# A change to a kernel

A Trainium2 kernel in Tile. Each change is traced through the code before it is run; then its result is given, and at the end why.

## The inputs

From the reference program:

~~~python
D_MODEL = 1024
BATCH = 1
SEQ = 1024
DEPTH = 2
GRID_W = 64
CTX_LEN = 256
HEAD = 64
D_RWKV = D_MODEL // 2
H_RWKV = D_RWKV // HEAD
D_CONV = D_MODEL // 4
D_FOUR = D_MODEL - D_RWKV - D_CONV
FOUR_GROUP = 64
G_FOUR = D_FOUR // FOUR_GROUP
LORA_W = 64
LORA_A = 64
LORA_G = 128
D_RWKV_IN = 3 * D_RWKV + 2 * LORA_W + 2 * LORA_A + LORA_G
RWKV_SPLITS = (D_RWKV, 2 * D_RWKV, 3 * D_RWKV, 3 * D_RWKV + LORA_W, 3 * D_RWKV + 2 * LORA_W,
               3 * D_RWKV + 2 * LORA_W + LORA_A, 3 * D_RWKV + 2 * LORA_W + 2 * LORA_A)
D_IN = D_RWKV_IN + 3 * D_CONV + D_FOUR
CONV_W = 3
N_GROUPS = 4
EXPERTS_PER_GROUP = 8
N_EXPERTS = N_GROUPS * EXPERTS_PER_GROUP
TOP_K = 2
D_EXPERT = D_MODEL // 2
MOE_BLOCK = 128
RMS_EPS = 1e-6
GN_EPS = 64e-5
kernel_name = "hybrid_rwkv7_shortconv_fourier_hmoe_dit"
_drawn_inputs = setup_inputs
def setup_inputs(seed: int = 0) -> dict:
    key = jax.random.key(seed)
    k = jax.random.split(key, 32)
    f32 = jnp.float32
    L, D = DEPTH, D_MODEL
    def nrm(i, shape, s):
        return jax.random.normal(k[i], shape, f32) * s
    return {
        "x": nrm(0, (BATCH, SEQ, D), 1.0),
        "c": nrm(1, (BATCH, D), 1.0),
        "ctx": nrm(2, (BATCH, CTX_LEN, D), 1.0),
        "c_ctx": nrm(3, (D,), 1.0),
        "ada_w": nrm(4, (L, D, 6 * D), 0.5 * D ** -0.5),
        "ada_b": nrm(5, (L, 6 * D), 0.02),
        "norm1_g": 1.0 + nrm(6, (L, D), 0.05),
        "norm2_g": 1.0 + nrm(7, (L, D), 0.05),
        "w_in": nrm(8, (L, D, D_IN), D ** -0.5),
        "mu_shift": jax.random.uniform(k[9], (L, D_RWKV_IN), f32),
        "decay_w0": jax.random.uniform(k[10], (L, 2, D_RWKV), f32, -6.0, -1.0),
        "decay_w2": nrm(11, (L, 2, LORA_W, D_RWKV), 0.5 * LORA_W ** -0.5),
        "iclr_a0": nrm(12, (L, 2, D_RWKV), 0.1),
        "iclr_a2": nrm(13, (L, 2, LORA_A, D_RWKV), 0.5 * LORA_A ** -0.5),
        "gate_g2": nrm(14, (L, LORA_G, D_RWKV), LORA_G ** -0.5),
        "k_k": 0.85 + nrm(15, (L, D_RWKV), 0.05),
        "k_a": 1.0 + nrm(16, (L, D_RWKV), 0.05),
        "r_k": nrm(17, (L, H_RWKV, HEAD), 0.1),
        "gn_w": 1.0 + nrm(18, (L, D_RWKV), 0.05),
        "gn_b": nrm(19, (L, D_RWKV), 0.02),
        "conv_w": nrm(20, (L, CONV_W, D_CONV), 0.5),
        "conv_gain": 1.0 + nrm(21, (L, D_CONV), 0.05),
        "four_gain": 1.0 + nrm(22, (L, D_FOUR), 0.05),
        "w_out": nrm(23, (L, D, D), D ** -0.5),
        "router_g_w": nrm(24, (L, D, N_GROUPS), D ** -0.5),
        "router_g_b": nrm(25, (L, N_GROUPS), 0.01),
        "router_e_w": nrm(26, (L, D, N_EXPERTS), D ** -0.5),
        "router_e_b": nrm(27, (L, N_EXPERTS), 0.01),
        "exp_gate": nrm(28, (L, N_EXPERTS, D, D_EXPERT), D ** -0.5),
        "exp_up": nrm(29, (L, N_EXPERTS, D, D_EXPERT), D ** -0.5),
        "exp_down": nrm(30, (L, N_EXPERTS, D_EXPERT, D), D_EXPERT ** -0.5),
        "final_g": 1.0 + nrm(31, (D,), 0.05),
    }
def setup_inputs(seed=0):
    import zlib
    import numpy as np
    out = dict(_drawn_inputs(seed))
    spreads = {}
    factors = {'decay_w2': 4.782,
     'iclr_a0': 5.141,
     'k_a': 2.698,
     'gn_w': 4.719,
     'gn_b': 7.865,
     'conv_gain': 3.537,
     'four_gain': 3.595,
     'router_g_b': 20.278,
     'router_e_b': 21.201,
     'norm2_g': 2.686}
    for name, (base, spread) in spreads.items():
        noise = np.random.default_rng([zlib.crc32(name.encode()), seed]).standard_normal(out[name].shape)
        drawn = base * np.exp(spread * noise) if base else spread * noise
        out[name] = __import__('jax').numpy.asarray(drawn.astype(out[name].dtype))
    for name, factor in factors.items():
        out[name] = (out[name] * factor).astype(out[name].dtype)
    return out
~~~

## The kernel

This version passes the check below. Parts that the changes do not touch are left out, as marked.

~~~python
import math
import numpy as np
from contextlib import contextmanager, nullcontext
import concourse.bass as bass
import concourse.tile as tile
import concourse.bacc as bacc
from concourse import mybir
F32 = mybir.dt.float32
F32R = mybir.dt.float32r
I32 = mybir.dt.int32
U32 = mybir.dt.uint32
AF = mybir.ActivationFunctionType
OP = mybir.AluOpType
# ... lines 14 to 16 left out
P = 128
D = 1024
L = 1024
LC = 256
T = L + LC
NT = T // P
# ... lines 23 to 28 left out
C = 64
NCH = T // C
# ... lines 31 to 42 left out
HT, HC = T // 2, NCH // 2
# ... lines 44 to 47 left out
for _n, _w in (("g1", 8), ("mu", 15), ("w0", 8), ("a0", 8), ("kk", 4), ("ka", 4), ("rk", 4), ("gnw", 4),
# ... lines 49 to 52 left out
class Pace:
    def __init__(self, tc):
        self.tc, self.points, self.left, self.later, self.last = tc, [], 0.0, [], None
        self.open = False
    HOLD = 1e9
    def go(self):
        if self.cost == self.HOLD:
            self.left = 0.0
# ... lines 61 to 64 left out
    def point(self, mm, weight):
        self.points.append((mm.ins, weight))
# ... lines 67 to 80 left out
    def feed(self, n):
        points, self.points = self.points, []
        total = sum(w for _, w in points)
        for ins, w in points:
            self.left += w * n / total
            first = True
            while self.cost is not None and self.left > self.cost / 2:
                self.left -= self.cost
                self.one(self.tc.issue_after(ins) if first else nullcontext())
                first = False
    def free(self, n=1e9, until=None):
# ... lines 92 to 94 left out
class K:
    def __init__(self, tc, a):
        self.tc, self.nc, self.a = tc, tc.nc, a
    def vec(self, n, i=0, w=None):
        o, ww = VOFF[n]
        return self.vt[:, o + i:o + i + (w or 1)]
# ... lines 101 to 105 left out
        return self.sp.tile(shape, dt, name="hl", bufs=NH)
# ... lines 107 to 122 left out
        before = {}
# ... lines 124 to 130 left out
    def split(self, hi, lo, src, eng=None):
        nc = self.nc
        nc.scalar.activation(hi, src, AF.Copy)
        (eng or nc.vector).tensor_tensor(lo, src, hi.bitcast(F32), op=OP.subtract)
    def consts(self, pool):
        nc, a = self.nc, self.a
        self.ident = pool.tile([P, P], F32, name="ident")
        nc.sync.dma_start(self.ident, a["ident"])
# ... lines 139 to 166 left out
    def ada(self, cols, wt, bt, ps, dst=None):
        nc, a = self.nc, self.a
        st = {}
        part = [slice(32 * q, 32 * q + 2) for q in range(2 * len(cols))]
        half = [(l, slice(c0 + q * 512, c0 + (q + 1) * 512)) for l, c0 in cols for q in range(2)]
        def loads(k):
            ws = []
            for l, c0 in cols:
                ws.append(wt())
                nc.sync.dma_start(ws[-1], a["ada_w"][l, k * P:(k + 1) * P, c0:c0 + 1024])
            if k == KD - 1:
                st["b"] = bt()
                for p, (l, cs) in zip(part, half):
                    nc.sync.dma_start(st["b"][p, :], a["ada_b"][l, cs][None, :].to_broadcast([2, 512]))
            return ws
        def work(k, ws):
            if k == 0:
                st["ps"] = ps()
            for q, p in enumerate(part):
                nc.tensor.matmul(st["ps"][p, :], self.cc[:, k, :], ws[q // 2][:, q % 2 * 512:q % 2 * 512 + 512],
                                 start=(k == 0), stop=(k == KD - 1))
# ... lines 188 to 190 left out
            for q, (p, (l, cs)) in enumerate(zip(part, half)):
                nc.vector.tensor_tensor(b[p, :], st["ps"][p, :], b[p, :], op=OP.add)
                if dst is None:
# ... lines 194 to 196 left out
                for j in range(4):
                    nc.tensor.matmul(pt[:, 2 * j:2 * j + 2], b[p, j * P:(j + 1) * P], self.ident[p, p], start=True,
                                     stop=True)
                nc.vector.tensor_copy(dst[:, 4 * q:4 * q + 4].rearrange("p q s -> p (q s)"), pt[:, :8])
        return [(lambda k=k: loads(k), lambda ws, k=k: work(k, ws)) for k in range(KD)]
    def norm_tile(self, xt, sp, n=D):
# ... lines 203 to 207 left out
        nc.scalar.activation(sd, ss, AF.Sqrt, bias=self.eps[:, 0:1], scale=1.0 / n)
        r = sp.tile([P, 1], F32, name="nrm_r")
        nc.vector.reciprocal(r, sd)
        return r
    def begin(self, l):
        tc, nc = self.tc, self.nc
        self.hp = tc.alloc_tile_pool(name="hp", bufs=1, reuse_waits="tile")
        self.hh = self.hp.tile([P, KD, T], F32R, name="hh")
        self.hl_ = self.hp.tile([P, KD, T], F32R, name="hl")
        self.n1 = tc.alloc_tile_pool(name="n1", bufs=2, reuse_waits="tile")
        self.n1p = tc.alloc_tile_pool(name="n1p", bufs=2, space=PSUM, reuse_waits="tile")
        self.am = self.n1.tile([P, 8, 2], F32, name="am", bufs=1)
        self.vt = self.vts[l]
        self.pre = {}
    def begun(self):
        self.n1p.release()
        self.n1.release()
    def weights(self, l, j):
        hp = self.hp
        wr = hp.tile([P, KD, P], F32, name="wr")
        self.nc.sync.dma_start(wr, self.a["w_in"][l, j])
        wh = hp.tile([P, KD, P], F32R, name="wh", bufs=2)
        wl = hp.tile([P, KD, P], F32R, name="wl", bufs=2)
        self.split(wh, wl, wr)
        return wh, wl
    def scales(self):
        nc = self.nc
        nc.vector.scalar_tensor_tensor(self.am, self.mc[:, 8:16], 1.0,
                                       self.vec("g1", 0, 8)[:, :, None].to_broadcast([P, 8, 2]),
                                       op0=OP.add, op1=OP.mult)
    def norm1(self, t0, xs):
        nc = self.nc
        n, w = len(xs), 1 if t0 < 2 else 0
        for k in range(KD):
            ps = self.n1p.tile([P, 512], F32, name="n1ps", bufs=4)
            for i, xn in enumerate(xs):
                nc.tensor.transpose(ps[:, i * P:(i + 1) * P], xn[:, k * P:(k + 1) * P], self.ident)
            hf = self.n1.tile([P, 512], F32, name="hf", bufs=3)
            if k % 2:
                nc.scalar.activation(hf[:, :n * P], ps[:, :n * P], AF.Identity, bias=self.mc[:, k, w:w + 1],
                                     scale=self.am[:, k, w:w + 1])
            else:
                nc.vector.tensor_scalar(hf[:, :n * P], ps[:, :n * P], self.am[:, k, w:w + 1],
                                        self.mc[:, k, w:w + 1], op0=OP.mult, op1=OP.add)
            sl = slice(t0 * P, (t0 + n) * P)
            self.split(self.hh[:, k, sl], self.hl_[:, k, sl], hf[:, :n * P], nc.gpsimd if k % 4 == 3 else None)
    def start(self, x):
        nc, tc = self.nc, self.tc
        self.begin(0)
        wp = tc.alloc_tile_pool(name="ad", bufs=2, side="right", reuse_waits="tile")
        pp = tc.alloc_tile_pool(name="adp", bufs=1, space=PSUM, reuse_waits="tile")
        w_a = lambda: wp.tile([P, 1024], F32, name="w", bufs=10)
        p_a = lambda: pp.tile([P, 512], F32, name="ps", bufs=2)
        b_a = lambda: wp.tile([P, 512], F32, name="b", bufs=2)
        mc = self.ada([(0, 0), (0, D)], w_a, b_a, p_a, self.mc)
        xs = []
        for t in range(NT):
            xt = wp.tile([P, D], F32, name="xt", bufs=NT)
            nc.sync.dma_start(xt, x[t * P:(t + 1) * P, :])
            r = self.norm_tile(xt, wp)
            nc.vector.tensor_scalar(xt, xt, r, None, op0=OP.mult)
            xs.append(xt)
            if t == 1:
                for loads, work in mc:
                    work(loads())
                self.scales()
        for j in (12, 13):
            self.pre[j] = self.weights(0, j)
        for t0, n in ((0, 2), (2, 4), (6, 4)):
            self.norm1(t0, xs[t0:t0 + n])
        for p in (pp, wp):
            p.release()
        self.begun()
    def inproj(self, l, last):
        nc, tc, a = self.nc, self.tc, self.a
        t0_, ns = (2, 1) if last else (0, 2)
        tl = slice(t0_ * P, T)
        hh, hl = self.hh, self.hl_
        sp = tc.alloc_tile_pool(name="ip", bufs=1, reuse_waits="tile")
        un = tc.alloc_tile_pool(name="un", bufs=1, side="right", reuse_waits="tile")
        pp = tc.alloc_tile_pool(name="ipp", bufs=1, space=PSUM, reuse_waits="tile")
        qp = tc.alloc_tile_pool(name="ipq", bufs=1, space=PSUM, reuse_waits="tile")
        up = tc.alloc_tile_pool(name="unp", bufs=1, space=PSUM, side="right", reuse_waits="tile")
# ... lines 291 to 298 stand in the diff
        rst = un.tile([P, HT], F32, name="rst")
        nc.vector.memset(rst, 1.0)
        nc.vector.memset(rst.rearrange("q (u t) -> q u t", t=C)[:, :, 0:1], 0.0)
        msk = un.tile([P, 2, 2, P], F32, name="msk")
        nc.sync.dma_start(msk, a["amask"])
        w2 = un.tile([P, 512], F32, name="w2")
        a2 = un.tile([P, 512], F32, name="a2")
        nc.sync.dma_start(w2, a["decay_w2"][l])
        nc.sync.dma_start(a2, a["iclr_a2"][l])
        zs = sp.tile([P, T], F32, name="zs")
        nc.gpsimd.memset(zs, 0.0)
        bk_ = [up, 2]
        def bank():
            return bk_[0].tile([P, 1024], F32, name="ps1", bufs=bk_[1])
        def project(j, use, ctx=True):
            wh, wl = self.pre.pop(j) if j in self.pre else self.weights(l, j)
            for c0, n in NCK if ctx else NCK[1:]:
                ps = None
                for k in range(KD):
                    for i, (w, h) in enumerate(((wh, hh), (wh, hl), (wl, hh))):
                        with (yield n / 512):
                            if ps is None:
                                ps = pp.tile([P, 512], F32, name="pb", bufs=2)
                                pace.open = True
                            mm = nc.tensor.matmul(ps[:, :n], w[:, k, :], h[:, k, c0:c0 + n], start=(k == 0 and i == 0),
                                                  stop=(k == KD - 1 and i == 2))
                        pace.last = mm.ins
                use(ps[:, :n], slice(c0, c0 + n))
                pace.open = False
                between()
        tags = ["X", "X", "gt", "zt", "ar", "bk"]
        def w_a():
            tags.append(tags.pop(0))
            return un.tile([P, D], F32, name=tags[-1], bufs=2 if tags[-1] == "X" else 1)
        adas, loaded = [], []
        for c0 in (2 * D, 4 * D):
            adas += self.ada([(l, c0), (l, c0 + D)], w_a, lambda: un.tile([P, 512], F32, name="kd", bufs=2),
                             lambda: qp.tile([P, 512], F32, name="pq"))
        def between():
            while adas and len(loaded) < 3:
                loads, work = adas.pop(0)
                loaded.append((work, loads()))
            if loaded:
                work, ws = loaded.pop(0)
                work(ws)
        def evac(new):
            dst = []
            def use(ps, sl):
                if not dst:
                    dst.append(new())
                nc.scalar.activation(dst[0][:, sl], ps, AF.Copy)
            return dst, use
        def times(dst):
            return lambda ps, sl: nc.vector.tensor_tensor(dst[:, sl], dst[:, sl], ps, op=OP.mult)
        def shifted(j, name, bufs=1, ctx=True):
            dst, use = evac(lambda: (un if name == "la" else sp).tile([P, T], F32, name=name, bufs=bufs))
            yield from project(j, use, ctx)
            z = dst[0]
            zl = z[:, LC:].rearrange("p (r c) -> p r c", c=64)
            sl = zs[:, LC:].rearrange("p (r c) -> p r c", c=64)
            nc.sync.dma_start(sl[0:P:4, :, 1:], zl[0:P:4, :, :-1])
            nc.sync.dma_start(sl[1:P:4, :, :-1], zl[1:P:4, :, 1:])
            nc.sync.dma_start(zs[2:P:4, LC + 64:], z[2:P:4, LC:T - 64])
            nc.sync.dma_start(zs[3:P:4, LC:T - 64], z[3:P:4, LC + 64:])
            if ctx:
                nc.sync.dma_start(zs[0:P:2, 1:LC], z[0:P:2, :LC - 1])
                nc.sync.dma_start(zs[1:P:2, :LC - 1], z[1:P:2, 1:LC])
            else:
                nc.gpsimd.memset(z[:, :LC], 0.0)
            ts = slice(0, T) if ctx else slice(LC, T)
            nc.scalar.activation(z[:, ts], z[:, ts], AF.Copy, scale=om[:, j:j + 1])
            nc.vector.scalar_tensor_tensor(z[:, ts], zs[:, ts], self.vec("mu", j), z[:, ts], op0=OP.mult, op1=OP.add)
            return z
        def norms(p, k):
            sq = sp.tile([P, T], F32, name="v")
            nc.scalar.activation(sq, k, AF.Square, scale=self.vec("kk", p))
            def late():
                ps = qp.tile([P, 512], F32, name="pl")
                for t in range(NT):
                    with pace.after() if t == 0 else nullcontext():
                        nc.tensor.matmul(ps[:, 2 * t:2 * t + 2], sq[:, t * P:(t + 1) * P], self.hsel2, start=True,
                                         stop=True)
                inv = sp.tile([P, NT, 2], F32, name="inv", bufs=2)
                invf = inv.rearrange("q t e -> q (t e)")
                nc.scalar.activation(invf, ps[:, :2 * NT], AF.Sqrt)
                nc.vector.tensor_scalar(invf, invf, 1e-12, None, op0=OP.max)
                nc.vector.reciprocal(invf, invf)
                invs.append(inv)
# ... lines 387 to 397 stand in the diff
        cv = lambda t, hf: t[:, hf * HT:(hf + 1) * HT].rearrange("q (c t) -> q c t", t=C)
        flat = lambda v: v.rearrange("q c t -> q (c t)")
        def gates(p, hf, d, lw, la):
            t0 = hf * HT
            hs = slice(64 * d, 64 * d + 64)
            sg = un.tile([P, HC, C], F32, name="sg")
            aa = un.tile([P, HC, C], F32, name="aa")
            for i, (w, src, dst) in enumerate(((w2, lw, sg), (a2, la, aa))):
                ps = bank().rearrange("q (h t) -> q h t", h=2)[:, :, :320]
                for q in range(2):
                    mm = nc.tensor.matmul(ps[:, q], w[hs, p * P:(p + 1) * P],
                                          src[hs, t0 + 320 * q:t0 + 320 * (q + 1)], start=True, stop=True)
# ... lines 410 to 416 stand in the diff
            Ei = un.tile([P, HC, C], F32, name="Ei")
            nc.scalar.activation(E, sg, AF.Exp, scale=-CC)
            nc.scalar.activation(Ei, sg, AF.Exp, scale=CC)
            return aa, E, Ei
        def factors(p, hf, d, r, k, kk, g, kds):
            aa, E, Ei = g
            rev = slice(None, None, -1) if d else slice(None)
# ... lines 424 to 440 stand in the diff
            else:
                nc.vector.tensor_tensor(ar[:, 0, :, 1:], kk[:, :, C - 2::-1], E[:, :, :0:-1], op=OP.mult)
# ... lines 443 to 455 stand in the diff
                ps = bank().rearrange("q (e c s t) -> q e c s t", e=2, s=2, t=C)
# ... lines 457 to 463 stand in the diff
                    mv = msk[:, d, e].rearrange("q (s t) -> q s t", s=2)
                    nc.vector.tensor_tensor(Xs[e][:, :, c0:c0 + n].rearrange("q s c t -> q c s t"), ps[:, e, :n],
                                            mv[:, None].to_broadcast([P, n, 2, C]), op=OP.mult)
            for e in range(2):
                h, o = half(e), half(1 - e)
                X = Xs[e]
                sn = "q s (n c) t -> q (s n) (c t)"
                for v, rows in ((ar[h], h), (X[o], o)):
                    nc.sync.dma_start(self.rlD[d][e][img, rows, p, :].rearrange("m q x -> q m x"),
                                      v.rearrange(sn, c=2))
                nc.sync.dma_start(self.abD[d][hf * 5:hf * 5 + 5, h, 1, p, :].rearrange("n q x -> q n x"),
                                  X[h, 1].rearrange("q (n c) t -> q n (c t)", c=2))
                m = (2 * place[p, hf, d] + e) * HC
                nc.sync.dma_start(self.mats(self.gD, m, HC), X[h, 0])
# ... lines 478 to 485 stand in the diff
                ch = slice(hf * HC + c0, hf * HC + c0 + n)
                nc.sync.dma_start(self.btD[d][ch, :, p, :].rearrange("c q x -> q c x"), bt[:, :n])
        def inverse(u0, n, eng, new=None):
            j0, n = u0 * 4 * HC, n * 4 * HC
            if new is None:
                gt, tmp = (un.tile([P, w], F32, name=name)[:n] for w, name in ((1024, "gt"), (256, "tmp")))
            else:
                gt = new()[:n]
                gt, tmp = gt[:, :1024], gt[:, 1024:1280]
            gt = gt.rearrange("q (i a) -> q i a", a=32)
            nc.sync.dma_start(gt, self.diag(self.gD, j0, n))
            nc.gpsimd.memset(gt.rearrange("q s t -> q (s t)")[:, 0:1024:33], 1.0)
            for j in range(30, 0, -1):
                w = 31 - j
                tv = tmp[:, :j * w].rearrange("q (i a) -> q i a", a=w)
                eng.tensor_tensor(tv, gt[:, 0:j, j:j + 1].to_broadcast([n, j, w]),
                                  gt[:, j:j + 1, j + 1:32].to_broadcast([n, j, w]), op=OP.mult)
                eng.tensor_tensor(gt[:, 0:j, j + 1:32], gt[:, 0:j, j + 1:32], tv, op=OP.add)
            def finish():
                if new is None:
                    xt = un.tile([P, 32, 32], F32, name="zt")[:n]
                    nc.scalar.activation(xt, gt.rearrange("q i a -> q a i"), AF.Copy)
                    nc.sync.dma_start(self.diag(self.gD, j0, n), gt)
                else:
                    xs = [qp.tile([P, 512], F32, name=name)[:n].rearrange("q (a i) -> q a i", i=32)
                          for name in ("pq", "pl")]
                    for x, sl in zip(xs, (slice(0, 16), slice(16, 32))):
                        nc.scalar.activation(x, gt[:, :, sl].rearrange("q i a -> q a i"), AF.Copy)
                    nc.sync.dma_start(self.diag(self.gD, j0, n), gt)
                    xt = gt
                    for x, sl in zip(xs, (slice(0, 16), slice(16, 32))):
                        nc.scalar.activation(xt[:, sl], x, AF.Copy)
                nc.sync.dma_start(self.diag(self.xD, j0, n), xt)
            return finish
        def merge(u, new, bank="pq"):
            p, hf, d = places[u]
            mt = new()
            AM = mt[:, :HC * C].rearrange("q (u t) -> q u t", t=C)
            XP = mt[:, HC * C:HC * C + HC * 32].rearrange("q (u t) -> q u t", t=32)
            ro = [(slice(64 * e, 64 * e + 32), slice(64 * e + 32, 64 * e + 64)) for e in range(2)]
            lo, hi = slice(0, 32), slice(32, 64)
            for e, (r, o) in enumerate(ro):
                m = (2 * u + e) * HC
                nc.sync.dma_start(AM[64 * e:64 * e + 64], self.mats(self.gD, m, HC))
                nc.sync.dma_start(XP[r], self.mats(self.xD, m, HC)[lo, :, lo])
            def work(ctx):
                for st in range(2):
                    pq = qp.tile([P, 512], F32, name=bank)[:, :HC * 32].rearrange("q (u t) -> q u t", t=32)
                    for c in range(HC):
                        for r, o in ro:
                            with ctx:
                                if st == 0:
                                    mm = nc.tensor.matmul(pq[o, c, :], AM[r, c, hi], XP[r, c, :], start=True, stop=True)
                                else:
                                    mm = nc.tensor.matmul(pq[r, c, :], XP[o, c, :], AM[o, c, hi], start=True, stop=True)
                            ctx = nullcontext()
                    pace.point(mm, W_MERGE)
                    for e, (r, o) in enumerate(ro):
                        if st == 0:
                            nc.scalar.activation(XP[o], pq[o], AF.Copy)
                        else:
                            nc.scalar.activation(AM[r, :, hi], pq[r], AF.Copy)
                nc.sync.dma_start(self.abD[d][hf * 5:hf * 5 + 5, :, 0, p, :].rearrange("n q x -> q n x"),
                                  AM.rearrange("q (n c) t -> q n (c t)", c=2))
            return work
        def values(p):
            zo = yield from shifted(8 + p, "v")
            nc.sync.dma_start(self.vT[p], zo)
            def late():
                for t0 in range(0, NT, 4):
                    n = min(4, NT - t0)
                    ps = qp.tile([P, 512], F32, name="pl").rearrange("q (t e d) -> q t e d", e=2, d=C)
                    for t in range(n):
                        with pace.after() if t == 0 else nullcontext():
                            nc.tensor.transpose(ps[:, t].rearrange("q e d -> q (e d)"),
                                                zo[:, (t0 + t) * P:(t0 + t + 1) * P], self.ident)
                    vt = un.tile([P, 4, 2, C], F32, name="bt", bufs=2)
                    nc.scalar.activation(vt[:, :n], ps[:, :n], AF.Copy)
                    for e in range(2):
                        nc.sync.dma_start(self.vE[e][t0 * P:(t0 + n) * P, p * C:(p + 1) * C].rearrange(
                            "(t q) d -> q t d", q=P), vt[:, :n, e, :])
            pace.defer(Q_LATE, late)
        def conv(i):
            dst, use = evac(lambda: sp.tile([P, T], F32, name="r", bufs=2))
            yield from project(17 + i, use, not last)
            z = dst[0]
            yield from project(19 + i, times(z), not last)
            y = sp.tile([P, T], F32, name="k", bufs=2)
            nc.vector.tensor_scalar(y[:, tl], z[:, tl], self.vec("cw", 2 + i), None, op0=OP.mult)
            for s0, n in SEG[1:] if last else SEG:
                nc.vector.scalar_tensor_tensor(y[:, s0 + 1:s0 + n], z[:, s0:s0 + n - 1], self.vec("cw", i),
                                               y[:, s0 + 1:s0 + n], op0=OP.mult, op1=OP.add)
                nc.vector.scalar_tensor_tensor(y[:, s0:s0 + n - 1], z[:, s0 + 1:s0 + n], self.vec("cw", 4 + i),
# ... lines 579 to 587 left out
        def conv_norm(ys):
            ys, sq = zip(*ys)
            yield from pause(Q_NORM[0])
            ps = bank()
# ... lines 592 to 595 left out
            inv = sp.tile([P, NT, 2], F32, name="inv", bufs=2).rearrange("q t e -> q (t e)")[:, t0_:NT]
            nc.scalar.activation(inv, ps[:, t0_:NT], AF.Sqrt, bias=self.eps[:, 0:1], scale=1.0 / 256)
            nc.vector.reciprocal(inv, inv)
            yield from pause(Q_NORM[1])
            for c0 in range(t0_, NT, 5):
                n = min(5, NT - c0)
                ps = bank()
                for t in range(n):
                    nc.tensor.matmul(ps[:, t * P:(t + 1) * P], inv[:, c0 - t0_ + t:c0 - t0_ + t + 1].to_broadcast([P, P]),
                                     self.ident, start=True, stop=True)
                sl = slice(c0 * P, (c0 + n) * P)
                for i in range(2):
                    nc.vector.scalar_tensor_tensor(ys[i][:, sl], ys[i][:, sl], self.vec("cg", i), ps[:, :n * P],
# ... lines 609 to 611 left out
        def spill(i):
            dst, use = evac(lambda: sp.tile([P, T], F32, name="v"))
            yield from project(21 + i, use, not last)
            nc.sync.dma_start(self.fD[i][:, tl], dst[0][:, tl])
        def fourier(i):
# ... lines 617 to 631 left out
            for t0 in range(0, nt, 4):
                ps = bank()
# ... lines 634 to 638 left out
                nc.scalar.activation(xc[:, t0:t0 + n].rearrange("q t s c -> q (t s c)"), ps[:, :256 * n], AF.Copy)
            nc.sync.dma_start(self.xcD[:, :nt, :, i * P:(i + 1) * P].rearrange("q t s c -> q (t s) c"),
                              xc[:, :nt].rearrange("q t s c -> q (t s) c"))
            ps = bank()
# ... lines 643 to 645 left out
            nc.scalar.activation(xe[:, :ns].rearrange("q s c -> q (s c)"), ps[0:1, :P * ns], AF.Copy)
# ... lines 647 to 679 left out
        units = [(p, hf, d) for p in range(2) for hf in range(2) for d in range(2)]
# ... lines 681 to 685 left out
        pace.free(until=lambda: rks and invs)
        pace.free(Q_FIRST[last])
        zt = lambda: un.tile([P, 1024], F32, name="zt")
        x2 = lambda: un.tile([P, 1024], F32, name="X", bufs=2)
        by_l = lambda: sp.tile([P, T], F32, name="lw")
        prev, merging = None, None
        for u, (p, hf, d) in enumerate(units):
# ... lines 693 to 696 left out
            g = gates(p, hf, d, *lw)
            if prev is not None:
                attn(*prev)
            if u % 2 == 0:
                kk, kds = heads(p, hf, rks[p][1], invs[p]), []
            prev = (p, hf, d) + factors(p, hf, d, *rks[p], kk, g, kds)
# ... lines 703 to 713 left out
        mg = [merge(9 + i, new, ("pq", "pl")[i % 2]) for i, new in enumerate((x2, x2, lambda: un.tile([P, 1024], F32, name="bk")))]
# ... lines 715 to 721 left out
        un.release()
# ... lines 723 to 743 left out
    def fourier2(self, last, sp, pp):
# ... lines 745 to 759 left out
        def finish(ps_u, v, m, n=2):
            d = sp.tile([P, 2, 256], F32, name="fd", bufs=2)
            if v is None:
                nc.scalar.activation(d[:m, :n].rearrange("q s c -> q (s c)"), ps_u, AF.Copy)
            else:
                nc.scalar.activation(d[:m, 1], ps_u, AF.Copy)
# ... lines 766 to 772 left out
            nc.scalar.activation(r[:m, :n], ss[:m, :n], AF.Sqrt, bias=self.eps[:m, 0:1], scale=1.0 / 256)
            nc.vector.reciprocal(r[:m, :n], r[:m, :n])
            for i in range(n):
                nc.scalar.activation(d[:m, i], d[:m, i], AF.Copy, scale=r[:m, i:i + 1])
            return d
        def middle(_):
# ... lines 779 to 791 left out
            for i in range(2):
                nc.vector.tensor_scalar(mid[:, :ns, i], ps[:, :ns, i], self.vec("fg", i), None, op0=OP.mult)
# ... lines 794 to 799 left out
        def rows(s, lt, dt):
# ... lines 801 to 815 left out
            for q in range(2):
                for i in range(2):
                    nc.tensor.transpose(pt[:, q, i], d[:, q, i * P:(i + 1) * P], self.ident)
            last = lt == n - 1
            lo = 1 if lt == 0 else 0
            w = P - lo
            fz = self.ld([P, 2, 2, P + 1], F32)
            for i in range(2):
                nc.vector.tensor_scalar(fz[:, 0, i, :P], pt[:, 0, i], self.vec("fg", i), None, op0=OP.mult)
                rv = pt[:, 1, i, P - 1:0:-1] if lo else pt[:, 1, i, ::-1]
                nc.vector.tensor_scalar(fz[:, 1, i, 1:1 + w], rv, self.vec("fg", i), None, op0=OP.mult)
# ... lines 827 to 852 left out
        return bass.AP(tensor=t.tensor, offset=t.offset + m * U_, ap=[[C, C], [U_, n], [1, C]])
    @staticmethod
    def diag(t, b, n):
        return bass.AP(tensor=t.tensor, offset=t.offset + b * Q, ap=[[Q, n], [C, 32], [1, 32]])
    def scan(self, l, last):
        nc, a = self.nc, self.a
        sp, pp = self.sc, self.scp
# ... lines 860 to 865 left out
        def half(e):
            return slice(64 * e, 64 * e + 64)
        def load(d, n):
# ... lines 869 to 871 left out
            for e in range(2):
                RL = ld([P, 2, 4, 2, C], F32)
# ... lines 874 to 877 left out
            AB = ld([P, 2, 4, 2, C], F32)
            nc.sync.dma_start(AB.rearrange("q s p c t -> q (s p c t)"), self.abD[d][hg].rearrange("q s p x -> q (s p x)"))
            ABs[d, n] = AB
            BT = ld([P, 2, 4, 2, C], F32)
# ... lines 882 to 887 left out
        def values(d, n):
            VS = self.st([P, 2, 2, 4, C], F32)
            VSs[d, n] = VS
            t0 = 2 * seq[d][n] * C
            for e in range(2):
                nc.sync.dma_start(VS[half(1 - e), :, e].rearrange("q c p d -> q c (p d)"),
                                  self.vE[e][t0:t0 + 2 * C, :].rearrange("(c q) d -> q c d", q=C))
        def step(d, n, i):
            RL, BT, AB = RLs[d, n], BTs[d, n], ABs[d, n]
# ... lines 897 to 899 left out
            VS = VSs[d, n]
            RS = pp.tile([P, 2, 4, C], F32, name="pR", bufs=2)
            YU = pp.tile([P, 2, 4, C], F32, name="pU", bufs=2)
            for p in range(4):
                for e in range(2):
                    mm = nc.tensor.matmul(RS[half(e), 0, p, :], RL[e][:, 0, p, c, :], VS[:, c, e, p, :],
                                          start=(p == 0), stop=True, skip_group_check=True)
            if read:
                for p in range(4):
                    for e in range(2):
                        mm = nc.tensor.matmul(YU[half(e), 0, p, :], RL[e][:, 1, p, c, :], VS[:, c, e, p, :],
                                              start=(p == 0), stop=False, skip_group_check=True)
            self.pace.point(mm, W_SCAN[0])
            RH = sp.tile([P, 4, C], F32, name="RH", bufs=2)
            nc.scalar.activation(RH, RS[:, 0], AF.Copy)
            for p in range(4):
                for e in range(2):
                    h = half(e)
                    mm = nc.tensor.matmul(YU[h, 1, p, :], AB[h, 0, p, c, :], RH[h, p, :],
                                          start=(p == 0 and not read), stop=True, skip_group_check=True)
            self.pace.point(mm, W_SCAN[1])
            for e in range(2):
                nc.scalar.activation(VS[half(e), c, e], YU[half(e), 1], AF.Copy, scale=-1.0)
            nxt = (n, order(d)[1]) if i == 0 else (n + 1, order(d)[0]) if n < 9 else None
            if nxt is not None:
                for p in range(4):
                    for e in range(2):
                        mm = nc.tensor.matmul(RS[half(e), 1, p, :], BT[:, c, p, e, :], VS[:, c, e, p, :],
                                              start=False, stop=True, skip_group_check=True)
                self.pace.point(mm, W_SCAN[2])
# ... lines 930 to 932 left out
                nc.vector.tensor_tensor(ST[d], tm, self.wc[d][:, :, ch:ch + 1].to_broadcast([P, 4, C]), op=OP.mult)
                nc.vector.tensor_copy(VN[half(0), nxt[1], 0], ST[d][half(0)])
                nc.scalar.activation(VN[half(1), nxt[1], 1], ST[d][half(1)], AF.Copy)
            if read:
                for p in range(4):
                    for e in range(2):
                        h = half(e)
# ... lines 940 to 942 left out
                nc.scalar.activation(yt, YU[:, 0], AF.Copy)
# ... lines 944 to 946 left out
        for d in range(2):
            for e in range(2):
                nc.gpsimd.memset(VSs[d, 0][half(e), order(d)[0], e], 0.0)
# ... lines 950 to 964 left out
    def reader(self, l):
        nc, a = self.nc, self.a
        sp, pp = self.sp, self.scp
# ... lines 968 to 971 left out
        for h in range(2):
            for p in range(4):
                hs = slice(64 * h, 64 * h + 64)
                nc.vector.tensor_scalar(blk[hs, p, hs], self.ones[hs, 0:64], self.vec("rk", p)[hs], None, op0=OP.mult)
        def readout(t, early=False):
            tk = slice(t * P, (t + 1) * P)
            pool, name = (self.pp, "pA") if early else (self.scp, "pR")
            bank = lambda: pool.tile([P, 4, P], F32, name=name, bufs=2)
            bufs = [self.ld([P, 2, 512], F32) for _ in range(2)]
            y, yb = (bufs[0][:, d].rearrange("q (e p d) -> q e p d", e=2, p=4) for d in range(2))
            for d, dst in ((0, y), (1, yb)):
                nc.sync.dma_start(dst.rearrange("q e p d -> q e (p d)"), self.yD[d][:, tk].rearrange("e q x -> q e x"))
# ... lines 984 to 996 left out
            nc.gpsimd.tensor_tensor(y, y, mean[:, :, None].to_broadcast([P, 8, C]), op=OP.subtract)
# ... lines 998 to 1000 left out
            nc.scalar.activation(var, var, AF.Sqrt, bias=self.eps[:, 1:2], scale=1.0 / C)
            nc.vector.reciprocal(var, var)
            yn = bufs[0][:, 1].rearrange("q (p e d) -> q p e d", p=4, e=2)
            for e in range(2):
                nc.vector.tensor_tensor(yn[:, :, e, :], y[:, 4 * e:4 * e + 4, :],
                                        var[:, 4 * e:4 * e + 4, None].to_broadcast([P, 4, C]), op=OP.mult)
            ps = bank()
# ... lines 1008 to 1012 left out
            ps = bank()
            for p in range(4):
                nc.tensor.transpose(ps[:, p, :], bufs[0][:, 1, p * P:(p + 1) * P], self.ident)
            for p in range(4):
                nc.scalar.activation(o[:, p, :], ps[:, p, :], AF.Identity, bias=self.vec("gnb", p),
                                     scale=self.vec("gnw", p))
            nc.vector.tensor_tensor(o, o, vv, op=OP.add)
            ps = bank()
# ... lines 1021 to 1037 left out
    def outproj(self, l, last, xin, xmid, hx, readout, ots, route):
        nc, a = self.nc, self.a
        sp, pp = self.sp, self.pp
        def row(src):
            return src[None, :].to_broadcast([P, D])
# ... lines 1043 to 1046 left out
        nc.sync.dma_start(rb, a["router_b"][l][None, :].to_broadcast([P, 36]))
# ... lines 1048 to 1062 left out
        def transposed(src, k4, hT):
            pt = self.scp.tile([P, 4, P], F32, name="pU", bufs=2)
            for k in range(4):
                kk = k4 * 4 + k
                nc.tensor.transpose(pt[:, k, :], src[:, kk * P:(kk + 1) * P], self.ident)
            nc.scalar.activation(hT[:, k4 * 4:k4 * 4 + 4], pt, AF.Copy)
# ... lines 1069 to 1079 left out
        def project(t, ot, md, i, pair, near, at):
            tk = slice(t * P, (t + 1) * P)
# ... lines 1082 to 1087 left out
            for n in range(2):
                fs = slice(n * 512, (n + 1) * 512)
# ... lines 1090 to 1105 left out
            nc.scalar.activation(r, ss, AF.Sqrt, bias=self.eps[:, 0:1], scale=1.0 / D)
# ... lines 1107 to 1139 left out
    def router(self, last, R):
        nc, a = self.nc, self.a
        sp, pp = self.sp, self.pp
# ... lines 1143 to 1152 left out
        def bc(v, w):
            return v.to_broadcast([P, n, w])
        def onehot(vals, w, pre):
# ... lines 1156 to 1159 left out
            ib = iob[:, None, 0:w].to_broadcast([P, n, w])
# ... lines 1161 to 1165 left out
        def route(pair, lg):
# ... lines 1167 to 1174 left out
            V.tensor_tensor(le4, Ex.rearrange("q t (g j) -> q t j g", g=4),
                            goh[:, :, None, :].to_broadcast([P, n, 8, 4]), op=OP.mult)
# ... lines 1177 to 1182 left out
            for c, oh in enumerate((oh1, oh2)):
                V.tensor_tensor(M[:, c].rearrange("q t (g j) -> q t g j", g=4),
                                goh[:, :, :, None].to_broadcast([P, n, 4, 8]),
                                oh[:, :, None, :].to_broadcast([P, n, 4, 8]), op=OP.mult)
# ... lines 1187 to 1190 left out
            nc.tensor.matmul(rk, self.ones, S[:, None].to_broadcast([P, n, 32]), start=True, stop=False)
# ... lines 1192 to 1222 left out
            for c in range(2):
                t2 = tl([n, 32], "t2", bufs=2)
                V.tensor_tensor(t2, M[:, c], io[:, None, 0:32].to_broadcast([P, n, 32]), op=OP.mult)
# ... lines 1226 to 1240 left out
        def finish():
# ... lines 1242 to 1252 left out
            V.tensor_tensor(c9, cnt[:, :, None].to_broadcast([P, 32, 9]), thr[:, None, :].to_broadcast([P, 32, 9]),
# ... lines 1254 to 1264 left out
            V.tensor_tensor(xq, oe[:, None, :].to_broadcast([P, NOV, 32]),
                            io[:, 0:NOV, None].to_broadcast([P, NOV, 32]), op=OP.is_le)
# ... lines 1267 to 1274 left out
            for c in range(2):
                r, e = ra[:, c, t0:], ea[:, c, t0:]
                b9 = tl([m, 9], "b9")
                V.tensor_tensor(b9, r.to_broadcast([P, m, 9]), thr[:, None, :].to_broadcast([P, m, 9]), op=OP.is_ge)
# ... lines 1279 to 1281 left out
                V.tensor_tensor(eq, e.to_broadcast([P, m, 32]), io[:, None, 0:32].to_broadcast([P, m, 32]), op=OP.is_equal)
                V.tensor_tensor(eq, eq, os_[:, None, :].to_broadcast([P, m, 32]), op=OP.mult)
# ... lines 1284 to 1306 left out
    def experts(self, l, hx, yb, R, finish, xmid, t0):
        nc, tc, a = self.nc, self.tc, self.a
        sp, pp = self.sp, self.pp
# ... lines 1310 to 1328 left out
        def cut(x, *pieces, pool=None):
            for i in pieces:
                w = x.w[i // 2][:, i % 2]
                hi, lo = (self.hl(list(w.shape), F32R) for _ in range(2))
                self.split(hi, lo, w, nc.gpsimd if i == pool else None)
                x.cut[i] = hi, lo
        def turn(x, k4):
# ... lines 1336 to 1338 left out
            for k in range(4):
                kk = k4 * 4 + k
                nc.tensor.transpose(pt[:, k, :], x.xg[:, kk * P:(kk + 1) * P], self.ident)
            self.split(x.xT[0][:, k4 * 4:k4 * 4 + 4], x.xT[1][:, k4 * 4:k4 * 4 + 4], pt)
        PASS = ((0, 0), (0, 1), (1, 0))
        def up(x, h):
# ... lines 1345 to 1348 left out
            for k in range(2):
                kk = 2 * h + k
                for o, w in ((x.g, gw), (x.u, uw)):
                    for i, (xi, wi) in enumerate(PASS):
                        nc.tensor.matmul(o, x.xT[xi][:, kk, :], w[wi][:, k, :], start=(kk == 0 and i == 0),
                                         stop=(kk == KD - 1 and i == 2))
# ... lines 1355 to 1359 left out
        def turned(x):
            pt = pp.tile([P, 4, P], F32, name="pm")
            x.h = self.wk([P, 2, 4, P], F32R)
            for f2 in (slice(0, 2), slice(2, 4)):
                for f in range(f2.start, f2.stop):
                    nc.tensor.transpose(pt[:, f, :], x.s[:, f * P:(f + 1) * P], self.ident)
# ... lines 1366 to 1374 left out
        def out(x):
            o = self.wk([P, D], F32)
            for n in range(2):
                nc.scalar.activation(o[:, n * 512:(n + 1) * 512], x.y[n], AF.Copy)
# ... lines 1379 to 1477 left out
    def combine(self, l, last, xmid, yb, R, xout, xts):
        nc, a = self.nc, self.a
        sp, sb = self.n1, self.sb
# ... lines 1481 to 1483 left out
        def row(src):
            r = self.xg()
            nc.sync.dma_start(r, src[None, :].to_broadcast([P, D]))
# ... lines 1487 to 1489 left out
        for t in range(2 if last else 0, NT):
# ... lines 1491 to 1496 left out
            tk = slice(t * P, (t + 1) * P)
# ... lines 1498 to 1502 left out
            nc.scalar.activation(y0, y0, AF.Copy, scale=R["gate"][:, t, 0:1])
# ... lines 1504 to 1509 left out
            nc.scalar.activation(r, ss, AF.Sqrt, bias=self.eps[:, 0:1], scale=1.0 / D)
# ... lines 1511 to 1521 left out
def dft(n, scale):
    k = np.arange(n)
    ang = 2 * np.pi * ((k[:, None] * k[None, :]) % n) / n
    return (np.cos(ang) * scale), (np.sin(ang) * scale)
def host(inputs):
# ... lines 1527 to 1546 left out
    A['ident'] = np.eye(128, dtype=np.float32)
# ... lines 1548 to 1590 left out
def trace(tc, a, out):
# ... lines 1592 to 1625 left out
    for l in range(DEPTH):
# ... lines 1627 to 1673 left out
        if last:
            k.n1 = tc.alloc_tile_pool(name="n1", bufs=2, reuse_waits="tile")
# ... lines 1676 to 1698 left out
~~~

## The check

Each version is built for the chip and then run in the instruction-level simulator with its race detector on. The run must end, and the outputs must be finite and agree with the reference within bounds. A version can fail by a data race, a semaphore race, a deadlock, NaN or inf, wrong values, a read of memory that it has not written, or a refusal by the build. The simulator fills memory that was never written with NaN and refuses most reads of bytes that still belong to an earlier tile. Tile gives a tile its slot at its first write; tiles of one tag take their slots in the order in which the code first writes them, while other ready work may be reordered; a deadlock over slots is found when the kernel is built.

## Change 1, to the kernel above

~~~diff
--- before.py
+++ after.py
@@ -291,8 +291,10 @@
         pace = Pace(tc)
         om = sp.tile([P, 15], F32, name="om")
         nc.vector.tensor_scalar(om, self.vec("mu", 0, 15), -1.0, 1.0, op0=OP.mult, op1=OP.add)
+        hka = sp.tile([P, 4], F32, name="hka")
+        nc.vector.tensor_scalar(hka, self.vec("ka", 0, 4), 0.5, None, op0=OP.mult)
         oka = sp.tile([P, 4], F32, name="oka")
-        nc.vector.tensor_scalar(oka, self.vec("ka", 0, 4), -1.0, 1.0, op0=OP.mult, op1=OP.add)
+        nc.vector.tensor_scalar(oka, self.vec("ka", 0, 4), -0.5, 1.0, op0=OP.mult, op1=OP.add)
         wah = sp.tile([P, 2, 8], F32, name="wah")
         nc.vector.tensor_scalar(wah[:, 0], self.vec("w0", 0, 8), 0.5, None, op0=OP.mult)
         nc.vector.tensor_scalar(wah[:, 1], self.vec("a0", 0, 8), 0.5, None, op0=OP.mult)
@@ -387,11 +389,11 @@
             pace.defer(Q_LATE, late)
         def heads(p, hf, k, inv):
             kk = un.tile([P, HT], F32, name="kk", bufs=2)
-            nc.gpsimd.tensor_copy(kk.rearrange("q (t e d) -> q t e d", e=2, d=64),
-                                 inv[:, 5 * hf:5 * hf + 5, :, None].to_broadcast([P, 5, 2, 64]))
             ps = bank()
             for t in range(5):
-                nc.tensor.matmul(ps[:, t * P:(t + 1) * P], kk[:, t * P:(t + 1) * P], self.ident, start=True, stop=True)
+                for e in range(2):
+                    nc.tensor.matmul(ps[64 * e:64 * e + 64, t * P:(t + 1) * P],
+                                     inv[:, 5 * hf + t, e:e + 1].to_broadcast([P, 64]), self.ident, start=True, stop=True)
             nc.vector.scalar_tensor_tensor(kk, k[:, hf * HT:(hf + 1) * HT], self.vec("kk", p), ps[:, :HT],
                                            op0=OP.mult, op1=OP.mult)
             return kk.rearrange("q (c t) -> q c t", t=C)
@@ -410,7 +412,8 @@
                 pace.point(mm, W_GATE[i])
                 nc.scalar.activation(flat(dst).rearrange("q (h t) -> q h t", h=2), ps, AF.Tanh,
                                      bias=wah[:, i, 4 * d + p:4 * d + p + 1], scale=0.5)
-                nc.vector.tensor_scalar(dst, dst, 0.5, 0.5, op0=OP.mult, op1=OP.add)
+                if i == 0:
+                    nc.scalar.activation(dst, dst, AF.Copy, bias=0.5, scale=0.5)
             rev = slice(None, None, -1) if d else slice(None)
             nc.vector.tensor_tensor_scan(flat(sg)[:, rev], rst, flat(sg)[:, rev], 0.0, op0=OP.mult, op1=OP.add)
             E = un.tile([P, HC, C], F32, name="E")
@@ -424,17 +427,14 @@
             e0 = 0 if d else C - 1
             nc.vector.tensor_copy(self.wc[d][:, p, hf * HC:(hf + 1) * HC], E[:, :, e0])
             kd = un.tile([P, HC, C], F32, name="kd", bufs=2)
-            nc.scalar.activation(kd, aa, AF.Identity, bias=oka[:, p:p + 1], scale=self.vec("ka", p))
+            nc.scalar.activation(kd, aa, AF.Identity, bias=oka[:, p:p + 1], scale=hka[:, p:p + 1])
             nc.vector.tensor_tensor(kd, kd, cv(k, hf), op=OP.mult)
             kds.append(kd)
-            nc.vector.tensor_tensor(aa, aa, Ei, op=OP.mult)
+            nc.vector.scalar_tensor_tensor(aa, aa, 1.0, Ei, op0=OP.add, op1=OP.mult)
             ar = un.tile([P, 2, HC, C], F32, name="ar")
-            bk = un.tile([P, HC, 2, C], F32, name="bk")
-            lo, hi = slice(0, 64), slice(64, 128)
-            nc.gpsimd.tensor_tensor(bk[hi, :, 0, :], kd[hi], Ei[hi], op=OP.mult)
-            nc.gpsimd.tensor_tensor(bk[hi, :, 1, :], kk[hi, :, rev], aa[hi, :, rev], op=OP.mult)
-            nc.vector.tensor_tensor(bk[lo, :, 1, :], kd[lo], Ei[lo], op=OP.mult)
-            nc.vector.tensor_tensor(bk[lo, :, 0, :], kk[lo, :, rev], aa[lo, :, rev], op=OP.mult)
+            bk = un.tile([P, 2, HC, C], F32, name="bk")
+            nc.vector.tensor_tensor(bk[:, 1], kd, Ei, op=OP.mult)
+            nc.vector.scalar_tensor_tensor(bk[:, 0], kk[:, :, rev], 0.5, aa[:, :, rev], op0=OP.mult, op1=OP.mult)
             if d == 0:
                 nc.vector.tensor_tensor(ar[:, 0, :, 1:], kk[:, :, 1:], E[:, :, :C - 1], op=OP.mult)
                 nc.vector.tensor_copy(ar[:, 0, :, 0:1], kk[:, :, 0:1])
@@ -443,13 +443,14 @@
                 nc.vector.tensor_copy(ar[:, 0, :, 0:1], kk[:, :, C - 1:C])
             nc.vector.tensor_tensor(ar[:, 1], cv(r, hf), E, op=OP.mult)
             if len(kds) == 2:
-                nc.gpsimd.tensor_tensor(kds[0], kds[0], kds[1], op=OP.add)
-                nc.gpsimd.tensor_tensor(kds[0], kds[0], cv(r, hf), op=OP.mult)
+                nc.vector.tensor_tensor(kds[0], kds[0], kds[1], op=OP.add)
+                nc.vector.tensor_tensor(kds[0], kds[0], cv(r, hf), op=OP.mult)
                 nc.sync.dma_start(self.prD[p][:, hf * HT:(hf + 1) * HT], flat(kds[0]))
             return ar, bk
         def attn(p, hf, d, ar, bk):
             GR = ((0, 5), (5, 5))
             half = lambda e: slice(64 * e, 64 * e + 64)
+            left = lambda e, c: bk[half(e), ::(1, -1)[e], c]
             img = slice(hf * HC, (hf + 1) * HC)
             Xs = [un.tile([P, 2, HC, C], F32, name="X", bufs=2) for _ in range(2)]
             for c0, n in ((0, 4), (4, 3), (7, 3)):
@@ -457,7 +458,7 @@
                 for c in range(n):
                     for e in range(2):
                         h = half(e)
-                        mm = nc.tensor.matmul(ps[:, e, c], bk[h, c0 + c].rearrange("q s t -> q (s t)"), ar[h, :, c0 + c, :],
+                        mm = nc.tensor.matmul(ps[:, e, c], left(e, c0 + c), ar[h, :, c0 + c, :],
                                               start=True, stop=True)
                 pace.point(mm, W_ATTN)
                 for e in range(2):
@@ -478,8 +479,10 @@
             for c0, n in GR:
                 ps = bank()
                 for c in range(n):
-                    mm = nc.tensor.transpose(ps[:, c * P:(c + 1) * P], bk[:, c0 + c].rearrange("q s t -> q (s t)"),
-                                             self.ident)
+                    for e in range(2):
+                        h = half(e)
+                        mm = nc.tensor.matmul(ps[:, c * P + 64 * e:c * P + 64 * e + 64], left(e, c0 + c),
+                                              self.ident[h, h], start=True, stop=True)
                 pace.point(mm, W_ATTN)
                 bt = un.tile([P, 5, P], F32, name="bt", bufs=2)
                 nc.scalar.activation(bt[:, :n].rearrange("q c t -> q (c t)"), ps[:, :n * P], AF.Copy)
~~~

### Trace

1. The hunks, in order.
 - Hunk 1: new `hka` [P,4] in `sp`, holding 0.5·ka. `oka` becomes 1−0.5·ka.
 - Hunk 2: `heads` drops the gpsimd fill of `kk`. Ten matmuls now read `inv` broadcast to 64 columns and write partition halves of `ps` (tag `ps1`).
 - Hunk 3: in `gates` the affine runs only for i=0 (`sg`), on ScalarE. `aa` stays a raw tanh.
 - Hunk 4: `kd` takes `hka`, and `aa` becomes (aa+1)·Ei. `bk` changes from [P,HC,2,C] to [P,2,HC,C] and is written whole by VectorE.
 - Hunk 5: the `kds` sums move from gpsimd to VectorE, and `left(e,c)` is added.
 - Hunk 6: the score matmul takes `left(e, c0 + c)` as its stationary operand.
 - Hunk 7: each 128-row transpose becomes two 64-row matmuls against `ident[h, h]`, writing neighbouring column blocks of `ps`.

2. Algebra of hunks 1, 3 and 4. Let th be the tanh, so the old aa was 0.5·th+0.5.
 - Old kd factor: ka·(0.5th+0.5)+1−ka = 0.5ka·th+1−0.5ka. The new one is `scale=hka`, `bias=oka`, which is the same value.
 - Old bk term: kk·(0.5th+0.5)·Ei. New: `aa, 1.0, Ei, op0=OP.add, op1=OP.mult` gives (th+1)Ei, and then `kk[:, :, rev], 0.5, aa[:, :, rev]` multiplies by 0.5·kk. Same value.
 - `sg` becomes 0.5·th+0.5 through `AF.Copy, bias=0.5, scale=0.5`. The Trainium skill's ScalarE page allows immediate scale and bias in func(scale·in+bias), so value and operand form agree.
 - `kd` reads `aa` before `aa` is overwritten in place, and Tile tracks that WAR dependency. The values close equal.

3. `hka` is written by VectorE from `self.vec("ka", 0, 4)` before any `factors` call, and it lies in `sp`, which the units also use. It adds 16 bytes plus padding per partition. `bk` keeps its byte count: 2·10·64·4 = 5120 either way. No space question of size arises.

4. `heads`: does ps still equal the transpose of the broadcast?
 - Old: ps[m, t·128+tok] = inv[tok, 5hf+t, m//64].
 - New, for t=0, e=0: the stationary operand is [128 tokens, 64 columns of step 0] and the moving operand is ident [128,128]. The output is partitions 0–63, columns 0–127, equal to inv[tok,5hf,0]. For e=1 the output is partitions 64–127.
 - The middle trip t=2 covers columns 256–383. The last, t=4, covers 512–639, wholly in the second bank.
 - Contraction is over all 128 rows, so both matmuls use every row group and differ only in column tile and quadrants. `start=True` clears only the written quadrants, and nothing accumulates.
 - The PSUM page allows different column tiles in one bank on disjoint partitions. A zero-step stationary operand already appears in `conv_norm` with the same form.
 - `kk` is now first written by `scalar_tensor_tensor`, which writes all 640 columns. No line reads it earlier.

5. Slots of `kk` and `inv`: can the moved first write close a cycle?
 - `kk` (bufs=2) is taken at every even u (0, 2, 4, 6 and on). The u=4 tile waits for the factors of u=0 and u=1, issued before it.
 - The last reader of `inv` becomes a PE matmul that needs a `ps1` slot. `attn(*prev)` precedes `heads` in the loop, and its banks are drained by its own VectorE and ScalarE reads.
 - Where `conv_norm` falls among the units depends on lines left out. Nothing printed forms a cycle.

6. New `bk` against `left`.
 - Old: lower half slots (0,1) = (kk·aa, kd·Ei); upper half (0,1) = (kd·Ei, kk·aa).
 - New: `bk[:, 0]` = kk·aa and `bk[:, 1]` = kd·Ei on all partitions.
 - `left(0,c)` walks s = 0,1 and gives (kk·aa, kd·Ei). `left(1,c)` walks s = 1,0 and gives (kd·Ei, kk·aa). Both match the old order.
 - The stationary pattern is [64 partitions][2, step ±640][64, step 1], 128 columns within the row of 1280 elements. For e=1, c=9 it starts at 640+576=1216 and steps back to 576, so it stays in the tile.
 - Whether the builder accepts a two-level free pattern for a stationary operand is not stated. The moving operand `ar[h, :, c0 + c, :]` already has such a pattern. This stays a small risk under H.

7. Score matmul, hunk 6. The output `ps[:, e, c]` comes from `bank().rearrange("q (e c s t) -> q e c s t", e=2, s=2, t=C)`.
 - 1024/2 = 512 fp32 per e, so e=0 fills one 2 KiB bank and e=1 the next.
 - Stationary rows are partitions 0–63 for e=0 and 64–127 for e=1: two row tiles, each with its own bank. This holds for n=4 (512 columns) and for n=3. No conflict here.

8. Back transpose, hunk 7. Values first: out[m, j] = Σ_k left[k,m]·I[k,j] = left[j,m], placed at column c·128+64e+j. The old transpose gave bk[64e+j, m] in the same column, so the values agree. `ident[h, h]` for e=1 is rows and columns 64–127, an identity whose partition start matches `left`.

9. Which PSUM cells do the two e-matmuls touch? For c=0: e=0 contracts rows 0–63 and writes partitions 0–127, columns 0–63. e=1 contracts rows 64–127 and writes partitions 0–127, columns 64–127. Both lie in bank 0 of `ps`, in all four quadrants.
 - c=2: columns 256–319 and 320–383, still bank 0.
 - c=4, the last of the first group: columns 512–575 and 576–639, both in bank 1. Each pair shares a bank, and e=1 of c is followed at once by e=0 of c+1, usually in that bank too.
 - Previously one transpose contracted all 128 partitions, so every row group took part and no second row tile existed.

10. Is anything ordering the two? They are adjacent on the PE queue, with disjoint columns and `start=True, stop=True`, and no wait stands between them.
 - The TensorE page says small-K matmuls on distinct row groups run concurrently, starting about 4 ns apart. Completing in program order does not keep their writes from overlapping.
 - The PSUM page says different row tiles may not access one bank at the same time, that software must synchronise them, and that two TensorE writes from different row tiles of one tiling mode to one bank × quadrant raise `PSUM_COLLISION` at 4 or more fp32 columns. Here there are 64 columns per matmul.
 - Tile gives two TensorE instructions queue order only, which does not suffice across row tiles. Each row tile would need its own bank or its own quadrants, or a wait or an explicit drain between them, and here both share one bank of `ps = bank()`, in the same quadrants. The suspicion does not close.

11. Do other matmul pairs share the fault? `merge` writes rows r to quadrant o, with the two e in different quadrants. `step` writes `YU[h, 1, p, :]` from rows h, also in different quadrants. `gates` uses a single `hs` per call. The hunk 7 loop is the printed place that puts two row tiles into one bank × quadrant.

12. Hunk 5's `kds` lines: the VectorE in-place add and multiply have the same inputs, and the DMA to `prD` reads afterwards. Fine.

13. Weighing. The arithmetic, layout and slots hold. The fault met first is the back transpose in `attn`: alternating row tiles write one PSUM bank with nothing ordering them, on every unit. A race detector that covers PSUM bank conflicts should report it at the first `attn`. The remaining doubt is whether it models concurrency between row tiles; if it does not, the values would pass. The forecast is a data race in the form of a bank conflict.

Verdict before the run: it fails with a data race (chance of passing: 36 in 100).

### Result

The version was refused by the build.

~~~text
AssertionError: matmul: the stationary operand (lhsT) lowers to [[1280, 64], [640, 2], [1, 64]], which must be a [K, M] pattern with exactly one free dimension (got 3 dims including the partition dim); slice or rearrange lhsT so its free dims merge (the compiler back end: "RHS AP can only have one free dimension")
  line 1699, in kernel: trace(tc, args, out)
  line 1631, in trace: beside = k.inproj(l, last)
  line 702, in inproj: attn(*prev)
  line 461, in attn: mm = nc.tensor.matmul(ps[:, e, c], left(e, c0 + c), ar[h, :, c0 + c, :],
~~~

## Trying a fix

The build stops at the score matmul, line 461: `left(e, c0 + c)` lowers to [[1280, 64], [640, 2], [1, 64]], two free dimensions where lhsT may have one. Step 6 saw this form but left it a small risk. `bk = un.tile([P, 2, HC, C]` sets it off: its slots lie HC·C = 640 apart, not 64. Restoring slot-inside-chunk order alone cures only e=0, since e=1 walks the slots backwards. Each half must therefore store its own slot order, in 128 adjacent elements; mending `bk` serves both `left` calls. Four half-partition VectorE writes supply it. The second `left` call, in the back transpose, also has the row-tile fault of steps 9 and 10, so one 128-row transpose returns there.

~~~diff
--- before.py
+++ after.py
@@ -433,7 +433,9 @@
             nc.vector.scalar_tensor_tensor(aa, aa, 1.0, Ei, op0=OP.add, op1=OP.mult)
             ar = un.tile([P, 2, HC, C], F32, name="ar")
-            bk = un.tile([P, 2, HC, C], F32, name="bk")
-            nc.vector.tensor_tensor(bk[:, 1], kd, Ei, op=OP.mult)
-            nc.vector.scalar_tensor_tensor(bk[:, 0], kk[:, :, rev], 0.5, aa[:, :, rev], op0=OP.mult, op1=OP.mult)
+            bk = un.tile([P, HC, 2, C], F32, name="bk")
+            for s, h in enumerate((slice(0, 64), slice(64, 128))):
+                nc.vector.tensor_tensor(bk[h, :, 1 - s, :], kd[h], Ei[h], op=OP.mult)
+                nc.vector.scalar_tensor_tensor(bk[h, :, s, :], kk[h, :, rev], 0.5, aa[h, :, rev], op0=OP.mult,
+                                               op1=OP.mult)
             if d == 0:
                 nc.vector.tensor_tensor(ar[:, 0, :, 1:], kk[:, :, 1:], E[:, :, :C - 1], op=OP.mult)
@@ -451,5 +453,5 @@
             GR = ((0, 5), (5, 5))
             half = lambda e: slice(64 * e, 64 * e + 64)
-            left = lambda e, c: bk[half(e), ::(1, -1)[e], c]
+            left = lambda e, c: bk[half(e), c].rearrange("q s t -> q (s t)")
             img = slice(hf * HC, (hf + 1) * HC)
             Xs = [un.tile([P, 2, HC, C], F32, name="X", bufs=2) for _ in range(2)]
@@ -480,8 +482,6 @@
                 ps = bank()
                 for c in range(n):
-                    for e in range(2):
-                        h = half(e)
-                        mm = nc.tensor.matmul(ps[:, c * P + 64 * e:c * P + 64 * e + 64], left(e, c0 + c),
-                                              self.ident[h, h], start=True, stop=True)
+                    mm = nc.tensor.transpose(ps[:, c * P:(c + 1) * P], bk[:, c0 + c].rearrange("q s t -> q (s t)"),
+                                             self.ident)
                 pace.point(mm, W_ATTN)
                 bt = un.tile([P, 5, P], F32, name="bt", bufs=2)
~~~

Each stationary operand now merges to [[1280, 64], [1, 128]], and `bk` keeps 5120 bytes per partition. The values match those of steps 2 and 6, and every half write has its inputs on the same partitions. The transpose has one row tile. The remaining risks are the 16-byte `hka` in a tight pool and `heads` reading `inv` on TensorE, which could upset slot order around `conv_norm`. Both look smaller than the fault removed. Chance of passing: 83 in 100.

The patched version passed the check.

The run confirms that the build accepts the operands and the values hold, not that the row-tile fault was real; the patched version was not run on a chip. It cures the refusal, and gives up the whole-width `bk` writes and hunk 7; of hunk 6 only the name `left` remains, for the same operand as before the change. "Each half must therefore store its own slot order" is false: 64-column matmuls per slot need no new order. The transpose's `bk` operand spans 128 partitions, not 64.

## Why change 1 failed

The rule comes from the message: lhsT needs exactly one free dimension, so the slots read together have to lie C elements apart and ascend. In the original kernel `bk[h, c0 + c].rearrange("q s t -> q (s t)")` met it: `[P, HC, 2, C]` kept both slots adjacent, and the half-partition writes gave each half its own slot order.

On a chip. The build refuses this version, so no program exists and nothing reaches a chip.

The trace in hindsight. Step 6 formed the refused pattern correctly and then left it as "a small risk under H" because `ar[h, :, c0 + c, :]` has such a pattern. That is the moving operand, and it says nothing about the stationary one.

The removed lines showed the difference: the old stationary operand was flattened to `(s t)` over adjacent slots, while `ar` was passed unflattened in the same call. Change 1 dropped the flattening and made it impossible.

Step 13 then wrote "The arithmetic, layout and slots hold", which is false of the layout of `bk`, and ranked the bank conflict first. An operand the build refuses comes before any simulated race.

The conflict of steps 9 and 10 was never run: it is likely real by the Trainium skill's PSUM page, which leaves it to software to synchronise different row tiles that write one bank. The patched version does not have it, since its back transpose contracts all 128 partitions at once.

To carry over. When a change relays out a tile used as a matmul's stationary operand, write its access pattern and check that the free dims merge into one; a two-level moving operand in the same call is no precedent.
